# A change to a kernel

A Trainium2 kernel in Tile. Each change is traced through the code before it is run; then its result is given, and at the end why.

## The inputs

From the reference program:

~~~python
D_MODEL = 1024
BATCH = 1
SEQ = 256
DEPTH = 2
ATTN_HEADS = 16
HEAD_DIM = 64
ATTN_WIDTH = ATTN_HEADS * HEAD_DIM
IDX_HEADS = 8
IDX_DIM = 64
IDX_SCALE = (IDX_HEADS ** -0.5) * (IDX_DIM ** -0.5)
TOPK_MAX = 256
Q_BLOCK = 128
ROPE_THETA = 10000.0
D_INNER = 2 * D_MODEL
SSM_HEAD_DIM = 64
SSM_HEADS = D_INNER // SSM_HEAD_DIM
SSM_GROUPS = 4
HEADS_PER_GROUP = SSM_HEADS // SSM_GROUPS
D_STATE = 128
SSM_CONV = 4
SSM_CHUNK = 256
XBC_WIDTH = D_INNER + 2 * SSM_GROUPS * D_STATE
D_FF = 2816
FFN_CONV = 3
EPS = 1e-6
SPLITS = (ATTN_WIDTH, ATTN_WIDTH, ATTN_WIDTH, IDX_HEADS * IDX_DIM, IDX_DIM, IDX_HEADS,
          D_INNER, XBC_WIDTH, SSM_HEADS, D_MODEL, D_MODEL)
IN_WIDTH = sum(SPLITS)
SPLIT_POINTS = tuple(int(v) for v in np.cumsum(SPLITS)[:-1])
DEPTH_2 = 1
N_HEADS = D_MODEL // HEAD_DIM
N_MOBA = N_HEADS // 4
N_FOX = (N_HEADS - N_MOBA) // 2
N_DIL = N_HEADS - N_MOBA - N_FOX
N_ALIBI = N_MOBA + N_DIL
MOBA_BLOCK = 256
MOBA_TOPK = 3
MOBA_QCHUNK = 32
def setup_inputs(seed=0):
    out = dict(first_inputs(seed))
    for name, value in second_inputs(seed + 1).items():
        if name != "x":
            out[name + "_2"] = value
    return out
def setup_inputs(seed=0):
    import zlib
    import numpy as np
    out = dict(_drawn_inputs(seed))
    spreads = {}
    factors = {'q_norm_g': 7.449,
     'k_norm_g': 7.283,
     'ssm_conv_b': 8.0,
     'd_skip': 3.242,
     'ffn_conv_b': 8.0,
     'attn_norm_2': 2.978,
     'q_gain_2': 6.313,
     'k_gain_2': 6.254,
     'out_gain_2': 4.468,
     'mlp_norm_2': 3.542}
    for name, (base, spread) in spreads.items():
        noise = np.random.default_rng([zlib.crc32(name.encode()), seed]).standard_normal(out[name].shape)
        drawn = base * np.exp(spread * noise) if base else spread * noise
        out[name] = __import__('jax').numpy.asarray(drawn.astype(out[name].dtype))
    for name, factor in factors.items():
        out[name] = (out[name] * factor).astype(out[name].dtype)
    return out
~~~

## The kernel

This version passes the check below. Parts that the changes do not touch are left out, as marked.

~~~python
from contextlib import ExitStack
import numpy as np
import concourse.bass as bass
import concourse.tile as tile
from concourse import mybir
from concourse._compat import with_exitstack
F32 = mybir.dt.float32
F32R = mybir.dt.float32r
I32 = mybir.dt.int32
AF = mybir.ActivationFunctionType
OP = mybir.AluOpType
AX = mybir.AxisListType
P = 128
T = 256
TS = T + 2
D = 1024
KD = 8
HEADS = 16
HD = 64
IDX_HEADS = 8
# ... lines 21 to 27 left out
NEG = -1e30
# ... lines 29 to 42 left out
def block_stack(ctx: ExitStack, tc: tile.TileContext, A, out, dbg=None):
    nc = tc.nc
    pool = ctx.enter_context(tc.tile_pool(name="sb", bufs=1))
    psum = ctx.enter_context(tc.tile_pool(name="ps", bufs=1, space=bass.MemoryType.PSUM))
    def sb(shape, tag, dtype=F32, bufs=1):
        return pool.tile(list(shape), dtype, tag=tag, name=tag, bufs=bufs)
# ... lines 49 to 51 left out
    def ps_acc():
        wide["n"] += 1
        return ps_sd() if wide["on"] and wide["n"] % 2 else ps_mm()
    def ps_sd():
        return psum.tile([P, 512], F32, tag="sd", name="sd", bufs=4)
    V, S, G, TE = nc.vector, nc.scalar, nc.gpsimd, nc.tensor
    def show(name, ap):
        if dbg is not None and name in dbg:
            nc.gpsimd.dma_start(dbg[name], ap)
    def bc(ap, shape):
        return ap.broadcast_to(list(shape))
    kc = sb([P, 704], "kc")
    nc.sync.dma_start(kc, A["consts"])
    ident = kc[:, 0:128]
    tri_ones = kc[:, 128:384]
    cneg = kc[:, 384:640]
    ones = kc[:, 256:384]
    inv_freq = kc[:, 640:672]
    onehot = kc[0:64, 672:704]
# ... lines 71 to 87 stand in the diff
        y = sb([P, n], f"rsq{n}", F32, 5 if n > 2 else 2)
        G.tensor_tensor(y, v, nhalf[:, 0:n], op=OP.pow)
        return y
    def log1p_exp(u, shape, tag):
        a = sb(shape, tag + "a")
# ... lines 93 to 95 left out
        S.activation(a, a, AF.Exp, scale=-1.0)
        V.tensor_scalar(z, a, 2.0, None, op0=OP.add)
        V.reciprocal(z, z)
        V.tensor_tensor(z, a, z, op=OP.mult)
        V.tensor_tensor(a, z, z, op=OP.mult)
# ... lines 101 to 103 left out
        V.scalar_tensor_tensor(q, q, 1.0, z, op0=OP.add, op1=OP.mult)
# ... lines 105 to 125 left out
        V.tensor_scalar(half, ang, 0.5, None, op0=OP.mult)
        V.tensor_tensor(x2, half, half, op=OP.mult)
# ... lines 128 to 135 left out
        V.scalar_tensor_tensor(ps_, ps_, 1.0, half, op0=OP.add, op1=OP.mult)
# ... lines 137 to 141 left out
        V.scalar_tensor_tensor(sin, pc_, 1.0, ps_, op0=OP.add, op1=OP.mult)
        V.tensor_scalar(sin, sin, 2.0, None, op0=OP.mult)
        V.tensor_tensor(cos, ps_, ps_, op=OP.mult)
# ... lines 145 to 167 left out
    S.activation(ctmp, cact, AF.Tanh, scale=0.5)
    V.scalar_tensor_tensor(cact, ctmp, 1.0, cact, op0=OP.add, op1=OP.mult)
    class Stream:
        def __init__(self, ap):
            self.ap, self.at = ap, 0
# ... lines 173 to 185 left out
        V.tensor_tensor(lo, src, hi.bitcast(F32), op=OP.subtract)
    def cm(ws, n_tiles, kt_n, xh, xl, evac):
        total, at = n_tiles * kt_n, 0
        acc = None
        while at < total:
            nb = min(16, total - at)
            raw = ws.load(nb * 128)
            for h0 in range(0, nb, 8):
                hb = min(8, nb - h0)
                wh, wl = split(raw[:, h0 * 128:(h0 + hb) * 128], hb * 128)
                for b in range(hb):
                    n, k = divmod(at, kt_n)
                    if k == 0:
                        acc = ps_acc()[:, 0:T]
                    w = slice(b * 128, b * 128 + 128)
                    TE.matmul(acc, wh[:, w], xh(k), start=k == 0, stop=False)
                    TE.matmul(acc, wh[:, w], xl(k), start=False, stop=False)
                    TE.matmul(acc, wl[:, w], xh(k), start=False, stop=k == kt_n - 1)
                    if k == kt_n - 1:
                        evac(n, acc)
                    at += 1
                yield
    def tm(ws, width, xh, xl, evac):
        raw = ws.load(8 * width)
        acc = ps_mm()[:, 0:2 * width].rearrange("p (t n) -> p t n", t=2)
# ... lines 211 to 223 left out
    def first(ws, items, xh, xl, evacs):
        total = sum(i[1] for i in items)
        per = min(KD, 2048 // total)
        part = max(1, 1024 // total)
        acc = [ps_acc() for _ in items]
        for k0 in range(0, KD, per):
            raw = ws.load(per * total)
            for k1 in range(0, per, part):
                m = min(part, per - k1)
                wh, wl = split(raw[:, k1 * total:(k1 + m) * total], m * total)
                for j in range(m):
                    k = k0 + k1 + j
                    o = j * total
                    for a, it in zip(acc, items):
                        w = slice(o, o + it[1])
                        o += it[1]
                        if it[0] == "c":
# ... lines 241 to 243 left out
                            TE.matmul(a[0:it[1], c], wl[:, w], xh(k)[:, c], start=False, stop=k == KD - 1)
                            continue
                        for t in range(2):
# ... lines 247 to 250 left out
                            TE.matmul(b, xh(k)[:, tk], wl[:, w], start=False, stop=k == KD - 1 and t == 1)
                yield
        for a, it, ev in zip(acc, items, evacs):
            ev(a[0:it[1]] if it[0] == "c" else a[:, 0:2 * it[1]].rearrange("p (t n) -> p t n", t=2))
    def weave(dense, side):
# ... lines 256 to 258 left out
        for g, _ in dense:
            for _ in g:
                done += 1
                while at < len(side) and at * n < done * len(side):
                    side[at]()
                    at += 1
                background()
# ... lines 266 to 271 stand in the diff
            n += 1
            background()
            while items and items[0][0] <= n:
                items.pop(0)[1]()
        for i in items:
            i[1]()
# ... lines 278 to 282 left out
    def defer(steps, f):
        later.append([steps, f])
    def background():
        for d in later:
            d[0] -= 1
        while later and later[0][0] <= 0:
            later.pop(0)[1]()
        tick["n"] += 1
        if ada_work and tick["n"] >= tick["per"]:
            tick["n"] -= tick["per"]
            ada_work.pop(0)()
# ... lines 294 to 298 left out
    def ada_steps(l, tags=None):
        ws = Stream(A[f"ada{l}"])
        mod, gain = mods[l], gains[l]
        def step(i):
            def f():
                raw = sb([P, 2, 1024], tags[i], bufs=1) if tags else sb([P, 2, 1024], "raw", bufs=RAW)
                nc.sync.dma_start(raw.rearrange("p a b -> p (a b)"), ws.ap[:, i * 2048:(i + 1) * 2048])
                for j in range(2):
                    n = i + 8 * j if i < 8 else 2 * i + j
                    V.scalar_tensor_tensor(raw[:, j], raw[:, j], 0.5, cact, op0=OP.mult, op1=OP.mult,
                                           accum_out=mod[:, n:n + 1])
                if i < 8:
                    m, b_ = [x.rearrange("p (a b) -> p a b", b=8)[:, :, i] for x in (mod[:, 0:16], par[l][:, 0:16])]
                    V.tensor_tensor(m, m, b_, op=OP.add)
                    V.scalar_tensor_tensor(gain[:, i:i + 1], mod[:, 8 + i:9 + i], 1.0, pcol(l, "norm1_g")[:, i:i + 1],
                                           op0=OP.add, op1=OP.mult)
                    return
                s = slice(2 * i, 2 * i + 2)
                V.tensor_tensor(mod[:, s], mod[:, s], par[l][:, s], op=OP.add)
                if 16 <= i < 20:
                    c = 2 * i - 32
                    V.scalar_tensor_tensor(gain[:, 8 + c:10 + c], mod[:, s], 1.0, pcol(l, "norm2_g")[:, c:c + 2],
                                           op0=OP.add, op1=OP.mult)
# ... lines 322 to 329 stand in the diff
            S.activation(sq, x, AF.Square)
            if self.seen == 1:
                self.acc = sq
            elif self.seen < self.n:
# ... lines 334 to 355 stand in the diff
        def __init__(self):
            self.h = sb([P, KD, T], "H0", F32R)
            self.l = sb([P, KD, T], "H1", F32R)
        def add(self, k, rows, gain, shift):
            a = sb([P, T], "t1k", bufs=9)
            V.scalar_tensor_tensor(a, xT[:, k], gain[:, k:k + 1], rows, op0=OP.mult, op1=OP.mult)
            if shift is None:
                split_act(a, self.h[:, k], self.l[:, k])
                return
            S.activation(self.h[:, k], a, AF.Identity, bias=shift[:, k:k + 1])
            V.scalar_tensor_tensor(self.l[:, k], a, shift[:, k:k + 1], self.h[:, k].bitcast(F32),
                                   op0=OP.add, op1=OP.subtract)
        def all(self, rows, gain, shift):
            for k in range(KD):
                self.add(k, rows, gain, shift)
        def parts(self):
            return (lambda k: self.h[:, k]), (lambda k: self.l[:, k])
    class Scaled(Normed):
        def __init__(self, tags):
            self.h = sb([P, KD, TS], tags[0], F32R)
            self.l = sb([P, KD, TS], tags[1], F32R)
        def add(self, k, gain, shift):
            h, l = self.h[:, k], self.l[:, k]
            S.activation(h[:, 0:T], xT[:, k], AF.Copy, scale=gain[:, k:k + 1])
            V.scalar_tensor_tensor(l[:, 0:T], xT[:, k], gain[:, k:k + 1], h[:, 0:T].bitcast(F32),
                                   op0=OP.mult, op1=OP.subtract)
            if shift is not None:
# ... lines 383 to 392 stand in the diff
                S.activation(u, u, AF.Identity, bias=b)
            ev(n, u)
        return f
    def transpose_heads(src, dst, n_pairs):
        def f():
            pt = ps_sd()
            for j in range(n_pairs):
                for t in range(2):
                    TE.transpose(pt[:, j * T + t * P: j * T + (t + 1) * P], src[:, t, j * P:(j + 1) * P], ident)
            for j in range(n_pairs):
                S.copy(dst(j), pt[:, j * T:(j + 1) * T])
        defer(3, f)
    def rope(acc, nh, ct, st, res):
# ... lines 406 to 408 left out
        t2 = sb([P, 2, 256], "rp2", bufs=2)[:, :, 0:w].rearrange("p t (h d) -> p t h d", d=HD)
        def tab(x, lo, hi):
            return bc(x[:, :, lo:hi].unsqueeze(2), [P, 2, nh, hi - lo])
        V.tensor_tensor(t1, a4, tab(ct, 0, 64), op=OP.mult)
# ... lines 413 to 415 left out
    def head_rstd(acc, nh, tok=None):
        w = nh * HD
        sq = sb([P, 2, 256], "rp2", bufs=2)[:, :, 0:w]
        if tok is None:
            S.activation(sq, acc, AF.Square)
        else:
            for t in range(2):
                S.activation(sq[:, t], acc[:, t], AF.Square, scale=tok[:, t:t + 1])
        v = sb([P, 2 * nh], "hv", bufs=2)
        V.tensor_reduce(v, sq.rearrange("p t (h d) -> p (t h) d", d=HD), AX.X, OP.add)
        V.tensor_scalar(v, v, 1.0 / HD, EPS, op0=OP.mult, op1=OP.add)
        y = rsqrt(v, 2 * nh)
        if tok is not None:
            V.tensor_tensor(y.rearrange("p (t h) -> p t h", t=2), y.rearrange("p (t h) -> p t h", t=2),
                            bc(tok.unsqueeze(2), [P, 2, nh]), op=OP.mult)
        return y
    def by_head(dst, src, r, nh):
        V.tensor_tensor(dst.rearrange("p t (h d) -> p t h d", d=HD),
                        src.rearrange("p t (h d) -> p t h d", d=HD),
                        bc(r.rearrange("p (t h) -> p t h", t=2).unsqueeze(3), [P, 2, nh, HD]), op=OP.mult)
    def softmax_steps(p, qt, kt, v, logits, o_evac):
        st = {}
        def scores():
            pr = sb([P, 2, 384], "P0", bufs=2)
            nm = sb([P, 4], "nm", bufs=3)
            sm = sb([P, 4], "smx", bufs=3)
            for j in range(2):
                sc = ps_sd()
# ... lines 444 to 457 left out
        def turned():
# ... lines 459 to 461 left out
            pb = ps_sd()
            for j in range(2):
                TE.transpose(pa[:, j * P:(j + 1) * P], pr[:, j, 0:P], ident)
            for i in range(2):
                for j in range(2):
                    TE.transpose(pb[:, (i * 2 + j) * P:(i * 2 + j + 1) * P],
                                 pr[:, j, P + i * P:2 * P + i * P], ident)
            S.copy(pts[:, 0].rearrange("p j n -> p (j n)"), pa[:, 0:T])
            S.copy(pts[:, 1:3].rearrange("p i j n -> p (i j n)"), pb)
            st["pts"] = pts
        def values():
            pts = st["pts"]
            po = ps_sd()
            for j in range(2):
                h = 2 * p + j
                rows_ = slice(j * HD, (j + 1) * HD)
                hc = slice(h * HD, (h + 1) * HD)
                TE.matmul(po[rows_, 0:P], v[:, 0, hc], pts[:, 0, j], start=True, stop=True)
                TE.matmul(po[rows_, P:T], v[:, 0, hc], pts[:, 1, j], start=True, stop=False)
                TE.matmul(po[rows_, P:T], v[:, 1, hc], pts[:, 2, j], start=False, stop=True)
            o_evac(p, po[:, 0:T])
        return [scores, turned, values]
    def lo_tiles(n, tags):
        big = [sb([P, KD, T], g_, F32R) for g_ in tags]
# ... lines 486 to 488 left out
    def first_layer(l, norm, scaled):
        ws = Stream(A[f"w{l}"])
        mod, gain = mods[l], gains[l]
        rw = rows[:, l * 192:(l + 1) * 192]
        g1h = sb([P, 8], "g1h")
        nd = Normed()
        hh, hl = nd.parts()
        oa = None
        def ev_ga(n, acc):
            nonlocal oa
            if oa is None:
                oa = sb([P, KD, T], "O")
            S.activation(oa[:, n], acc, AF.Tanh, scale=0.5)
        if scaled is None:
            steps = ada_steps(0, ["S0", "S1", "M", "O", "B2", "B3", "S0", "S1"])
            g = first(ws, [("c", P, T)] * 4, hh, hl, [lambda acc, n=n: ev_ga(n, acc[:, 0:T]) for n in range(4)])
            for k in range(KD):
                steps[k]()
                nd.add(k, norm.rows, gain[:, 0:8], mod[:, 0:8])
                if k % 2 == 1:
                    next(g)
            run(g)
            constants()
# ... lines 512 to 520 stand in the diff
        cwh = sb([P, 24, 4], "cwh")
        cbh = sb([P, 24], "cbh")
        V.tensor_scalar(cwh.rearrange("p a b -> p (a b)"), pcol(l, "conv_w"), 0.5, None, op0=OP.mult)
        V.tensor_scalar(cbh, pcol(l, "conv_b"), 0.5, None, op0=OP.mult)
        qc, qs_ = rope_tables(rw[:, 64:128], -0.125, "rq")
# ... lines 526 to 536 left out
            def f(acc):
                r = sb([P, 2, 256], "rp1", bufs=2)
                rope(acc, 4, ic, is_, r)
                transpose_heads(r, lambda p: iqt[:, 2 * i + p], 2)
            return f
        def ev_misc(acc):
# ... lines 543 to 547 left out
            V.tensor_tensor(dtu, acc[:, :, 72:104], bc(rw[:, 0:32].unsqueeze(1), [P, 2, 32]), op=OP.add)
        qr = [None] * 4
        def ev_q(i):
            def f(acc):
                qr[i] = head_rstd(acc, 4)
                x = sb([P, 2, 256], "rp1", bufs=2)
                rope(acc, 4, qc, qs_, x)
                transpose_heads(x, lambda p: qk[2 * i + p], 2)
            return f
        def ev_k(i):
            def f(acc):
                r = head_rstd(acc, 4)
                x = sb([P, 2, 256], "rp1", bufs=2)
                rope(acc, 4, kc_, ks_, x)
                by_head(x, x, r, 4)
                transpose_heads(x, lambda p: qk[8 + 2 * i + p], 2)
            return f
        def ev_v(i):
            def f(acc):
                S.copy(v[:, :, i * 256:(i + 1) * 256], acc)
            return f
# ... lines 569 to 576 left out
        def index_scores(h):
            def f():
                r = slice(h % 2 * HD, (h % 2 + 1) * HD)
                sc = ps_sd()
                TE.matmul(sc[:, 0:P], iqt[r, h // 2, 0:P], ikt[r, 0:P], start=True, stop=True)
                TE.matmul(sc[:, P:384], iqt[r, h // 2, P:T], ikt[r, 0:T], start=True, stop=True)
                rl = sb([P, 384], "rp2", bufs=2)
                S.activation(rl, sc[:, 0:384], AF.Relu)
                for t in range(2):
                    o, w = SPAN[t]
                    prev = cneg[:, T - w:T] if h == 0 else work[t]
                    V.scalar_tensor_tensor(work[t], rl[:, o:o + w], iw[:, t, h:h + 1], prev,
                                           op0=OP.mult, op1=OP.add)
            return f
        def keep(t):
            def f():
                o, w = SPAN[t]
                for _ in range(N_KEEP // 8):
                    m8 = sb([P, 8], "m8", bufs=2)
                    V.max(m8, work[t])
                    V.match_replace(work[t], m8, work[t], TAKEN)
                V.tensor_scalar(work[t], work[t], -2e38, -NEG, op0=OP.is_gt, op1=OP.mult)
                V.tensor_tensor(amask[:, o:o + w], work[t], cneg[:, T - w:T], op=OP.subtract)
            return f
        side = [index_scores(h) for h in range(IDX_HEADS)] + [keep(0), keep(1)]
# ... lines 602 to 607 left out
        def logits(p, t, j, sc, dst, nm, sm):
            o, w = SPAN[t]
            h4 = 2 * p % 4 + j
            V.tensor_tensor_reduce(dst, sc, amask[:, o:o + w], qr[p // 2][:, 4 * t + h4:4 * t + h4 + 1], 3e38,
                                   op0=OP.add, op1=OP.min, accum_out=nm)
            S.activation(dst, dst, AF.Exp, scale=-1.0, bias=nm, accum_out=sm)
        for p in range(8):
            side += softmax_steps(p, qk[p], qk[8 + p], v, logits, o_evac)
        xs = [sb([P, KD, T], f"S{i}") for i in range(2)]
        bcm = sb([P, KD, T], "M")
        def ev_xbc(n, acc):
            ch = n + 16 if n < 8 else n - 8
            dst = bcm[:, n] if n < 8 else xs[ch // 8][:, ch % 8]
            c = sb([P, T], "t1k", bufs=9)
            S.activation(c, acc, AF.Identity, scale=cwh[:, ch, 3:4], bias=cbh[:, ch:ch + 1])
# ... lines 623 to 627 left out
            V.scalar_tensor_tensor(dst, th, 1.0, c, op0=OP.add, op1=OP.mult)
        def ev_z(n, acc):
            th = sb([P, T], "t1k", bufs=9)
            S.activation(th, acc, AF.Tanh, scale=0.5)
            V.scalar_tensor_tensor(th, th, 1.0, acc, op0=OP.add, op1=OP.mult)
            x = xs[n // 8][:, n % 8]
            V.tensor_tensor(x, x, th, op=OP.mult)
        weave([(group(i), 6) for i in range(1, 4)] + [(cm(ws, 24, 8, hh, hl, ev_xbc), 24)], side)
        if l == 0:
            show("amask", amask), show("at0", ath[0].bitcast(F32)), show("xs", xs[0][:, 0])
# ... lines 638 to 640 left out
        core = {}
        def steps_dt():
# ... lines 643 to 647 left out
            S.activation(ae, rw[:, 32:64], AF.Exp)
            a2 = sb([P, 2, 2, 32], "a2")
            for t in range(2):
                for d in range(2):
                    V.scalar_tensor_tensor(a2[:, t, d], dt[:, t], -1.0, ae, op0=OP.mult, op1=OP.mult)
            pc = ps_sd()
            TE.matmul(pc[0:64, 0:T], a2[:, 0].rearrange("p a b -> p (a b)"), tri_ones, start=True, stop=False)
# ... lines 655 to 664 stand in the diff
            ncs = sb([P, 2, 32], "ncs")
            V.tensor_scalar(ncs.rearrange("p a b -> p (a b)"), pn[:, 0:64], -1.0, None, op0=OP.mult)
            core.update(dt=dt, cs2=cs2, ncs=ncs)
        def group_start(g):
            def f():
                pcb = ps_sd()
# ... lines 671 to 677 stand in the diff
                    for j in range(4):
                        c = 4 * g + j
                        TE.transpose(px[:, j * P:(j + 1) * P], xs[c // 8][:, c % 8, t * P:(t + 1) * P], ident)
                    V.tensor_tensor(xd[:, t].rearrange("p (h d) -> p h d", d=HD),
                                    px.rearrange("p (h d) -> p h d", d=HD),
                                    bc(core["dt"][:, t, 8 * g:8 * g + 8].unsqueeze(2), [P, 8, HD]), op=OP.mult)
# ... lines 684 to 722 stand in the diff
        tg = {}
        def ev_gate(n, acc):
            th = sb([P, T], "tg", bufs=3)
            S.activation(th, acc, AF.Tanh, scale=0.5)
# ... lines 727 to 754 stand in the diff
        ml = sb([P, KD, T], "S1", F32R)
        def ev_os(i):
            def f(n, acc):
                k = 2 * i + n
                b = sb([P, T], "t1k", bufs=9)
                V.scalar_tensor_tensor(b, tg[n], 1.0, acc, op0=OP.add, op1=OP.mult)
                G.tensor_tensor(oa[:, k], oa[:, k], b, op=OP.add)
                split_act(oa[:, k], mh[:, k], ml[:, k])
            return f
        for i in range(4):
# ... lines 765 to 771 stand in the diff
            norm.add(xT[:, n])
            sc.add(n, gain[:, 8:16], mod[:, 24:32])
        wide["on"] = True
        run(first(ws, [("c", P, T)] * 4, lambda k: mh[:, k], lambda k: ml[:, k],
                  [lambda acc, n=n: ev_out(n, acc[:, 0:T]) for n in range(4)]))
        run(cm(ws, 4, 8, lambda k: mh[:, k], lambda k: ml[:, k], lambda n, acc: ev_out(n + 4, acc)))
# ... lines 778 to 780 left out
        hh, hl = nd.parts()
# ... lines 782 to 788 left out
        def ev_up(n, acc):
# ... lines 790 to 793 left out
            S.activation(c, acc, AF.Identity, scale=w3[:, 2:3], bias=b_)
# ... lines 795 to 799 left out
                return
            th = sb([P, T], "t1k", bufs=9)
            S.activation(th, c, AF.Tanh)
            V.scalar_tensor_tensor(th, th, 1.0, c, op0=OP.add, op1=OP.mult)
# ... lines 804 to 818 stand in the diff
            norm2.add(xT[:, n])
            if l == 0:
                sc.add(n, gains[1][:, 0:8], mods[1][:, 0:8])
            else:
                sc.add(n, par2[:, 0:8], None)
        pace(2)
        run(cm(ws, 8, 22, lambda k: ph[k], lambda k: pl[k], ev_down))
        show(f"x{l}", xT)
        return norm2, sc
    def second_layer(norm, sc):
# ... lines 829 to 831 left out
        ws = Stream(A["w2"])
        nd = Normed()
        hh, hl = nd.parts()
        qk = [sb([P, T], f"Q{i}") for i in range(16)]
        v = sb([P, 2, 1024], "B2")
        gains = sb([P, 2, 1024], "B3")
# ... lines 838 to 864 stand in the diff
        def ev_g(n, acc):
            S.activation(gf[:, n], acc, AF.Tanh, scale=0.5)
        wide["on"] = False
        gate = {}
        raw = ws.load(48)
        wh, wl = split(raw[:, 0:48], 48)
        def forget_logits():
            acc = ps_sd()[0:6, 0:T]
            for k in range(KD):
                w = slice(6 * k, 6 * k + 6)
                TE.matmul(acc, wh[:, w], hh(k), start=k == 0, stop=False)
                TE.matmul(acc, wh[:, w], hl(k), start=False, stop=False)
                TE.matmul(acc, wl[:, w], hh(k), start=False, stop=k == 7)
            ft = sb([6, T], "t1k", bufs=9)
            S.copy(ft, acc)
            gate["ft"] = ft
        def forget_log():
            pf = ps_sd()
            for t in range(2):
                TE.transpose(pf[:, t * 6:(t + 1) * 6], gate["ft"][:, t * P:(t + 1) * P], ident[0:6, 0:6])
            V.tensor_tensor(fx, pf[:, 0:12].rearrange("p (t h) -> p t h", t=2),
                            bc(rows[:, 384:390].unsqueeze(1), [P, 2, 6]), op=OP.add)
# ... lines 887 to 893 left out
        def forget_sums():
            lf = gate["lf"]
            pc = ps_sd()
            TE.matmul(pc[0:32, 0:T], lf[:, 0], tri_ones, start=True, stop=False)
            TE.matmul(pc[0:32, P:T], lf[:, 1], tri_ones[:, 0:P], start=False, stop=True)
            cum = sb([32, T], "csf")
            S.copy(cum, pc[0:32, 0:T])
            gate["cum"] = cum
        def forget_tables():
            cum = gate["cum"]
            pn = ps_sd()
            for t in range(2):
                TE.transpose(pn[:, t * 32:(t + 1) * 32], cum[:, t * P:(t + 1) * P], ident[0:32, 0:32])
            gate["cumt"] = sb([P, 2, 32], "ncs")
            V.tensor_copy(gate["cumt"].rearrange("p a b -> p (a b)"), pn[:, 0:64])
            gate["mask"] = sb([P, N_FOX, T], "M")
            for h in range(N_FOX):
                pf = ps_sd()
                TE.matmul(pf[:, 0:T], bc(ident[0:32, h:h + 1], [32, P]), cum, start=True, stop=True)
                V.tensor_copy(gate["mask"][:, h], pf[:, 0:T])
        y = sb([P, KD, T], "S0")
        def o_evac(p, po):
            S.copy(y[:, p], po)
        def logits(p):
            def f(p, t, j, sc, dst, nm, sm):
                h = 2 * p + j
                w = SPAN[t][1]
                lo = T - w
                if N_MOBA <= h < N_MOBA + N_FOX:
                    f_ = h - N_MOBA
                    V.scalar_tensor_tensor(dst, sc, gate["cumt"][:, t, f_:f_ + 1], gate["mask"][:, f_, 0:w],
                                           op0=OP.add, op1=OP.subtract)
                    V.tensor_tensor_reduce(dst, dst, cneg[:, lo:T], -1.0, 3e38, op0=OP.add, op1=OP.min, accum_out=nm)
                    S.activation(dst, dst, AF.Exp, scale=-1.0, bias=nm, accum_out=sm)
                    return
                dil = h >= N_MOBA + N_FOX
                slope = SLOPES[h - N_MOBA - N_FOX] if dil else SLOPES[N_DIL + h]
                tab = dist_dil if dil else dist
                V.scalar_tensor_tensor(dst, tab[:, lo:T], slope, sc, op0=OP.mult, op1=OP.add)
                V.tensor_reduce(nm, dst, AX.X, OP.max, negate=True)
                if not dil:
                    S.activation(dst, dst, AF.Exp, bias=nm, accum_out=sm)
                else:
                    S.activation(dst, dst, AF.Exp, bias=nm)
                    V.scalar_tensor_tensor(dst, dst, 1.0, mult_dil[:, lo:T], op0=OP.mult, op1=OP.mult,
                                           accum_out=sm)
            return f
        og = sb([P, KD], "og")
        V.tensor_copy(og, par2[:, 8:16])
        V.tensor_scalar(og[:, 2:5], par2[:, 10:13], 0.5, None, op0=OP.mult)
# ... lines 944 to 960 stand in the diff
                for e in evs:
                    yield from tm(ws, 256, hh, hl, ev_v(i) if e == 2 else ev_qk(i, e))
            yield from cm(ws, 3, 8, hh, hl, ev_g)
        pair = [softmax_steps(p, qk[p], qk[8 + p], v, logits(p), o_evac) for p in range(8)]
        at = {0: (4, 5, 6), 1: (5, 6, 7), 2: (8, 11, 12), 3: (9, 12, 13), 4: (12, 17, 18), 5: (14, 18, 19),
# ... lines 966 to 975 stand in the diff
            norm.add(xT[:, n])
            sc.add(n, par2[:, 16:24], None)
        wide["on"] = True
        run(first(ws, [("c", P, T)] * 4, lambda k: yh[k], lambda k: yl[k],
                  [lambda acc, n=n: ev_out(n, acc[:, 0:T]) for n in range(4)]))
        run(cm(ws, 4, 8, lambda k: yh[k], lambda k: yl[k], lambda n, acc: ev_out(n + 4, acc)))
        show("x2", xT)
        nd = Normed()
        hh, hl = nd.parts()
        ph = pl = None
        def ev_up(n, acc):
            r = sb([P, T], "t1k", bufs=9)
# ... lines 988 to 996 stand in the diff
        run(g)
        run(cm(ws, 28, 8, hh, hl, lambda n, acc: ev_up(n + 4, acc)))
        def ev_down(n, acc):
            V.tensor_tensor(xT[:, n], acc, xT[:, n], op=OP.add)
            nc.scalar.dma_start(out[:, n], xT[:, n])
        run(cm(ws, 8, 32, lambda k: ph[k], lambda k: pl[k], ev_down))
    norm, scaled = Norm(KD, 1.0 / D, True), None
    for k in range(KD):
        norm.add(xT[:, k])
    nc.sync.dma_start(par[0], A["par0"])
    for l in range(2):
        norm, scaled = first_layer(l, norm, scaled)
    second_layer(norm, scaled)
def _cm(w, tiles=None):
    k, n = w.shape
    b = w.reshape(k // P, P, n // P, P).transpose(1, 2, 0, 3)
    if tiles is not None:
        b = b[:, tiles]
    return b.reshape(P, -1)
def _first(ws):
    return _tm(np.concatenate(ws, axis=1))
def _tm(w):
    return w.reshape(KD, P, -1).transpose(1, 0, 2).reshape(P, -1)
def _cols(v):
    return v.reshape(-1, P).T
def _pack_first(i, l):
    w = i["w_in"][l]
    ga, gm = w[:, 8808:9832], w[:, 9832:10856]
    parts = [_first([ga[:, 128 * n:128 * n + 128] for n in range(4)]), _tm(w[:, 3072:3328]), _tm(w[:, 3328:3584]),
             _tm(np.concatenate([w[:, 3584:3656], w[:, 8776:8808]], axis=1))]
    parts += [_tm(w[:, c + 256 * j:c + 256 * j + 256]) for j in range(4) for c in (0, 1024, 2048)]
    parts += [_cm(w[:, 5704:8776], list(range(16, 24)) + list(range(16)))]
    parts += [_cm(ga, [4, 5, 6, 7]), _cm(i["w_attn_o"][l])]
    parts.append(_cm(w[:, 3656:5704]))
    for j in range(4):
        parts += [_cm(gm, [2 * j, 2 * j + 1]), _cm(i["w_ssm_o"][l], [2 * j, 2 * j + 1])]
    up = i["w_up"][l]
    parts += [_first([i["w_out"][l][:, 128 * n:128 * n + 128] for n in range(4)]), _cm(i["w_out"][l], [4, 5, 6, 7]), _first([up[:, 128 * n:128 * n + 128] for n in (0, 22, 1, 23)]),
              _cm(up, [t for n in range(2, 22) for t in (n, 22 + n)]), _cm(i["w_down"][l])]
    return np.concatenate(parts, axis=1)
def _pack_second(i):
    w = i["w_in_2"][0]
    parts = [_first([w[:, c:c + 256] for c in (0, 1024, 2048)]), _tm(w[:, 3072:3078])]
    parts += [_tm(w[:, 1024 * c + 256 * j:1024 * c + 256 * j + 256])
              for j, cs in ((1, (0, 1)), (2, (0, 1)), (1, (2,)), (3, (0, 1)), (2, (2,)), (3, (2,))) for c in cs]
    up = i["w_up_2"][0]
    parts += [_cm(w[:, 3078:3462]), _first([i["w_out_2"][0][:, 128 * n:128 * n + 128] for n in range(4)]), _cm(i["w_out_2"][0], [4, 5, 6, 7]), _first([up[:, 128 * n:128 * n + 128] for n in range(4)]),
              _cm(up, list(range(4, 32))), _cm(i["w_down_2"][0])]
    return np.concatenate(parts, axis=1)
# ... lines 1046 to 1064 left out
def _layout(i):
# ... lines 1066 to 1071 left out
    rows = []
# ... lines 1073 to 1102 left out
~~~

## The check

Each version is built for the chip and then run in the instruction-level simulator with its race detector on. The run must end, and the outputs must be finite and agree with the reference within bounds. A version can fail by a data race, a semaphore race, a deadlock, NaN or inf, wrong values, a read of memory that it has not written, or a refusal by the build. The simulator fills memory that was never written with NaN and refuses most reads of bytes that still belong to an earlier tile. Tile gives a tile its slot at its first write; tiles of one tag take their slots in the order in which the code first writes them, while other ready work may be reordered; a deadlock over slots is found when the kernel is built.

## Change 1, to the kernel above

~~~diff
--- before.py
+++ after.py
@@ -71,17 +71,12 @@
     par = [sb([P, PCW], f"par{l}") for l in range(2)]
     par2 = sb([P, 24], "par2")
     rows = sb([P, 390], "rows")
-    identr = sb([P, 128], "identr", F32R)
-    maskr = sb([P, 384], "maskr", F32R)
     onehotr = sb([64, 32], "onehotr", F32R)
     def constants():
         nc.sync.dma_start(rows, A["rows"].partition_broadcast(P))
         nc.sync.dma_start(par[1], A["par1"])
         nc.sync.dma_start(par2, A["par2"])
-        V.tensor_copy(identr, ident)
         V.tensor_copy(onehotr, onehot)
-        for o, lo in ((0, 0), (P, P), (T, 0)):
-            V.tensor_scalar(maskr[:, o:o + P], tri_ones[:, lo:lo + P], -1.0, -NEG, op0=OP.add, op1=OP.mult)
     nhalf = sb([P, 8], "nhalf")
     G.memset(nhalf, -0.5)
     def rsqrt(v, n):
@@ -266,6 +261,10 @@
         while at < len(side):
             side[at]()
             at += 1
+    def some(g, n):
+        for _ in range(n):
+            next(g)
+            background()
     def run(g, items=()):
         items, n = list(items), 0
         for _ in g:
@@ -322,8 +321,8 @@
             return f
         return [step(i) for i in range(24)]
     class Norm:
-        def __init__(self, n, inv_n, keep=False):
-            self.n, self.inv_n, self.seen, self.keep = n, inv_n, 0, keep
+        def __init__(self, n, inv_n, keep=False, then=None):
+            self.n, self.inv_n, self.seen, self.keep, self.then = n, inv_n, 0, keep, then
         def add(self, x):
             self.seen += 1
             sq = sb([P, T], "nacc" if self.seen == 1 else "t1k", bufs=2 if self.seen == 1 else 9)
@@ -334,22 +333,32 @@
                 G.tensor_tensor(self.acc, self.acc, sq, op=OP.add)
             if self.seen < self.n:
                 return
+            self.last = sq
+            if self.then is None:
+                self.sums()
+                self.spread()
+                return
+            defer(1, self.sums)
+            defer(2, self.spread)
+        def sums(self):
             ss = ps_sd()
-            for i, a in enumerate((self.acc, sq)):
+            for i, a in enumerate((self.acc, self.last)):
                 for t in range(2):
                     TE.matmul(ss[:, t:t + 1], a[:, t * P:(t + 1) * P], ones[:, 0:1],
                               start=i == 0 and t == 0, stop=i == 1 and t == 1)
             v = sb([P, 2], "nv", bufs=2)
             V.tensor_scalar(v, ss[:, 0:2], self.inv_n, EPS, op0=OP.mult, op1=OP.add)
-            y = rsqrt(v, 2)
-            self.tok = y
+            self.tok = rsqrt(v, 2)
+        def spread(self):
             pb = ps_sd()
             for t in range(2):
-                TE.matmul(pb[:, t * P:(t + 1) * P], bc(y[:, t:t + 1], [P, P]), ident, start=True, stop=True)
+                TE.matmul(pb[:, t * P:(t + 1) * P], bc(self.tok[:, t:t + 1], [P, P]), ident, start=True, stop=True)
             self.rows = pb[:, 0:T]
             if self.keep:
                 self.rows = sb([P, T], "nrows")
                 S.copy(self.rows, pb[:, 0:T])
+            if self.then is not None:
+                self.then(self.rows)
     xT = sb([P, KD, T], "X")
     nc.scalar.dma_start(xT, A["xT"])
     class Normed:
@@ -383,10 +392,10 @@
                 c = bc(shift[:, k:k + 1], [P, 2])
                 V.tensor_copy(h[:, T:TS], c)
                 V.tensor_tensor(l[:, T:TS], c, h[:, T:TS].bitcast(F32), op=OP.subtract)
-    def behind(rows, shifted, ev, n):
+    def behind(norm, shifted, ev, n):
         def f(acc):
             u = sb([P, T], "t1k", bufs=9)
-            V.tensor_tensor(u, acc[:, 0:T], rows, op=OP.mult)
+            V.tensor_tensor(u, acc[:, 0:T], norm.rows, op=OP.mult)
             if shifted:
                 b = sb([P, 1], "sft", bufs=4)
                 V.tensor_copy(b, acc[:, T:T + 1])
@@ -512,9 +521,8 @@
             rotary()
         else:
             g = first(ws, [("c", P, TS)] * 4, *scaled.parts(),
-                      [behind(norm.rows, True, ev_ga, n) for n in range(4)])
-            for _ in range(4):
-                next(g)
+                      [behind(norm, True, ev_ga, n) for n in range(4)])
+            some(g, 4)
             nd.all(norm.rows, gain[:, 0:8], mod[:, 0:8])
             run(g)
         wide["on"] = False
@@ -655,10 +663,9 @@
             TE.matmul(pc[0:64, P:T], a2[:, 1].rearrange("p a b -> p (a b)"), tri_ones[:, 0:P], start=False, stop=True)
             csf = sb([64, T], "csf")
             S.copy(csf, pc[0:64, 0:T])
-            cs2 = sb([64, 384], "cs2", F32R)
-            V.tensor_copy(cs2[:, 0:T], csf)
-            V.tensor_tensor(cs2[32:64, 0:T], csf[32:64], cs2[32:64, 0:T].bitcast(F32), op=OP.subtract)
-            V.tensor_copy(cs2[:, T:384], cs2[:, P:T].bitcast(F32))
+            cs2 = sb([64, T], "cs2", F32R)
+            V.tensor_copy(cs2, csf)
+            V.tensor_tensor(cs2[32:64], csf[32:64], cs2[32:64].bitcast(F32), op=OP.subtract)
             pn = ps_sd()
             for t in range(2):
                 TE.transpose(pn[:, t * 32:(t + 1) * 32], csf[0:32, t * P:(t + 1) * P], ident[0:32, 0:32])
@@ -671,7 +678,8 @@
                 TE.matmul(pcb[:, 0:T], bcm[:, g, 0:P], bcm[:, 4 + g], start=True, stop=True)
                 TE.matmul(pcb[:, T:384], bcm[:, g, P:T], bcm[:, 4 + g, P:T], start=True, stop=True)
                 cb = sb([P, 384], "rp1", bufs=2)
-                S.copy(cb, pcb[:, 0:384])
+                V.tensor_tensor(cb[:, 0:T], pcb[:, 0:T], tri_ones, op=OP.mult)
+                V.tensor_tensor(cb[:, T:384], pcb[:, T:384], tri_ones[:, 0:P], op=OP.mult)
                 xd = sb([P, 2, 512], "PT", bufs=2)
                 for t in range(2):
                     px = ps_sd()
@@ -684,39 +692,45 @@
                 core.update(cb=cb, xd=xd)
             return f
         def pair(c):
-            def f():
+            w = {}
+            def weights():
+                pd = ps_sd()
+                e = sb([P, 2, 384], "P0", bufs=2)
+                for j in range(2):
+                    h = 2 * c + j
+                    p = pd[:, j * T:(j + 1) * T]
+                    TE.matmul(p, bc(onehotr[:, h:h + 1], [64, P]), core["cs2"], start=True, stop=True)
+                    S.activation(e[:, j, 0:T], p, AF.Exp, bias=core["ncs"][:, 0, h:h + 1])
+                    S.activation(e[:, j, T:384], p[:, P:T], AF.Exp, bias=core["ncs"][:, 1, h:h + 1])
+                V.scalar_tensor_tensor(e, e, 1.0, bc(core["cb"].unsqueeze(1), [P, 2, 384]), op0=OP.min, op1=OP.mult)
+                w["w"], w["xd"] = e, core["xd"]
+            def product():
                 py = ps_sd()
                 for j in range(2):
                     h = 2 * c + j
-                    pd = ps_sd()
-                    TE.matmul(pd[:, 0:384], bc(onehotr[:, h:h + 1], [64, P]), core["cs2"], start=True, stop=False)
-                    TE.matmul(pd[:, 0:384], identr, maskr, start=False, stop=True)
-                    e = sb([P, 384], "rp2", bufs=2)
-                    S.activation(e[:, 0:T], pd[:, 0:T], AF.Exp, bias=core["ncs"][:, 0, h:h + 1])
-                    S.activation(e[:, T:384], pd[:, T:384], AF.Exp, bias=core["ncs"][:, 1, h:h + 1])
-                    w = e
-                    V.tensor_tensor(w, e, core["cb"], op=OP.mult)
                     r = slice(j * HD, (j + 1) * HD)
                     hc = slice((h % 8) * HD, (h % 8 + 1) * HD)
-                    TE.matmul(py[r, 0:T], core["xd"][:, 0, hc], w[:, 0:T], start=True, stop=False)
-                    TE.matmul(py[r, P:T], core["xd"][:, 1, hc], w[:, T:384], start=False, stop=True)
+                    TE.matmul(py[r, 0:T], w["xd"][:, 0, hc], w["w"][:, j, 0:T], start=True, stop=False)
+                    TE.matmul(py[r, P:T], w["xd"][:, 1, hc], w["w"][:, j, T:384], start=False, stop=True)
                 x = xs[c // 8][:, c % 8]
                 V.scalar_tensor_tensor(x, x, pcol(l, "d_skip")[:, c:c + 1], py[:, 0:T], op0=OP.mult, op1=OP.add)
-            return f
+            return weights, product
+        def group_items(g):
+            a, b = zip(*[pair(c) for c in range(4 * g, 4 * g + 4)])
+            return [group_start(g), a[0], a[1], b[0], a[2], b[1], a[3], b[2], b[3]]
         def group_end(g):
-            def f():
-                tiles = [xs[c // 8][:, c % 8] for c in range(4 * g, 4 * g + 4)]
-                nm = Norm(4, 0.25 / 512)
-                for x in tiles:
-                    nm.add(x)
-                pb = nm.rows
+            def then(rows):
                 if g % 2 == 0:
                     yl.append(sb([P, KD, T], ("B2", "B3")[g // 2], F32R))
                 for c in range(4 * g, 4 * g + 4):
                     x = xs[c // 8][:, c % 8]
-                    V.scalar_tensor_tensor(x, x, gs[:, c:c + 1], pb, op0=OP.mult, op1=OP.mult)
+                    V.scalar_tensor_tensor(x, x, gs[:, c:c + 1], rows, op0=OP.mult, op1=OP.mult)
                     yh.append(sb([P, T], f"Q{c}", F32R))
                     split_act(x, yh[c], yl[c // 8][:, c % 8])
+            def f():
+                nm = Norm(4, 0.25 / 512, then=then)
+                for c in range(4 * g, 4 * g + 4):
+                    nm.add(xs[c // 8][:, c % 8])
             return f
         gs = sb([P, 16], "gs")
         V.tensor_scalar(gs, pcol(l, "ssm_g"), 0.5, None, op0=OP.mult)
@@ -727,28 +741,16 @@
             tg[n % 2] = th
         def ev_oa(n, acc):
             V.scalar_tensor_tensor(oa[:, n], oa[:, n], 1.0, acc, op0=OP.add, op1=OP.mult)
-        side = [steps_dt]
-        for g in range(2):
-            side += [group_start(g)] + [pair(c) for c in range(4 * g, 4 * g + 4)]
+        side = [steps_dt] + group_items(0) + group_items(1)
         ada_work.extend(ada_steps(l)[8:24])
         if l == 0:
             ada_work.extend(ada_steps(1)[0:8])
         pace(3.4 if l == 0 else 3.6)
         weave([(cm(ws, 4, 8, hh, hl, lambda n, acc: ev_ga(4 + n, acc)), 4),
                (cm(ws, 8, 8, lambda k: ath[k], lambda k: atl[k], ev_oa), 8)], side)
-        side = []
-        for g in range(2, 4):
-            side += [group_start(g)] + [pair(c) for c in range(4 * g, 4 * g + 4)]
-        zgen = cm(ws, 16, 8, hh, hl, ev_z)
-        for c in range(16):
-            if c % 2 == 0 or c % 8 == 1:
-                side.pop(0)()
-            next(zgen)
-            background()
-            if c % 4 == 3:
-                group_end(c // 4)()
-        for _ in zgen:
-            pass
+        side = group_items(2) + group_items(3)
+        items = [(1 + 14 * i // 17, f) for i, f in enumerate(side)] + [(4 * g + 4, group_end(g)) for g in range(4)]
+        run(cm(ws, 16, 8, hh, hl, ev_z), sorted(items, key=lambda x: x[0]))
         if l == 0:
             show("oa", oa[:, 0]), show("y0", xs[0][:, 0]), show("dt", core["dt"]), show("ncs", core["ncs"])
         mh = sb([P, KD, T], "S0", F32R)
@@ -765,7 +767,7 @@
             run(cm(ws, 2, 8, hh, hl, ev_gate))
             run(cm(ws, 2, 16, lambda k: yh[k], lambda k: yl[k // 8][:, k % 8], ev_os(i)))
         V.tensor_scalar(g1h, mod[:, 16:24], 0.5, None, op0=OP.mult)
-        norm = Norm(KD, 1.0 / D, True)
+        norm = Norm(KD, 1.0 / D, True, lambda r: None)
         sc = Scaled(("M", "O"))
         def ev_out(n, acc):
             V.scalar_tensor_tensor(xT[:, n], acc, g1h[:, n:n + 1], xT[:, n], op0=OP.mult, op1=OP.add)
@@ -804,15 +806,14 @@
             V.tensor_tensor(th, th, val[0], op=OP.mult)
             split_act(th, ph[i], pl[i])
         pace(1e9)
-        g = first(ws, [("c", P, TS)] * 4, *sc.parts(), [behind(norm.rows, True, ev_up, n) for n in range(4)])
-        for _ in range(4):
-            next(g)
+        g = first(ws, [("c", P, TS)] * 4, *sc.parts(), [behind(norm, True, ev_up, n) for n in range(4)])
+        some(g, 4)
         nd.all(norm.rows, gain[:, 8:16], mod[:, 24:32])
         ph = hi_tiles(22, ("M",))
         pl = lo_tiles(22, ("B2", "B3", "S0"))
         run(g)
         run(cm(ws, 40, 8, hh, hl, lambda n, acc: ev_up(n + 4, acc)))
-        norm2 = Norm(KD, 1.0 / D, True)
+        norm2 = Norm(KD, 1.0 / D, True, lambda r: None)
         sc = Scaled(("S1", "O"))
         def ev_down(n, acc):
             V.scalar_tensor_tensor(xT[:, n], acc, mod[:, 40 + n:41 + n], xT[:, n], op0=OP.mult, op1=OP.add)
@@ -838,27 +839,26 @@
         nc.sync.dma_start(gains, A["gains2"].partition_broadcast(P))
         V.tensor_scalar(gains[:, 0], gains[:, 0], 0.125, None, op0=OP.mult)
         fx = sb([P, 2, 6], "fx")
-        def ev_qk(i, which, tok=None):
+        def ev_qk(i, which, late=None):
             def f(acc):
-                r = head_rstd(acc, 4, tok)
+                r = head_rstd(acc, 4, late and late.tok)
                 x = sb([P, 2, 256], "rp1", bufs=2)
                 V.tensor_tensor(x, acc, bc(gains[:, which, i * 256:(i + 1) * 256].unsqueeze(1), [P, 2, 256]),
                                 op=OP.mult)
                 by_head(x, x, r, 4)
                 transpose_heads(x, lambda p: qk[8 * which + 2 * i + p], 2)
             return f
-        def ev_v(i, tok=None):
+        def ev_v(i, late=None):
             def f(acc):
                 dst = v[:, :, i * 256:(i + 1) * 256]
-                if tok is None:
+                if late is None:
                     S.copy(dst, acc)
                     return
                 for t in range(2):
-                    S.activation(dst[:, t], acc[:, t], AF.Copy, scale=tok[:, t:t + 1])
-            return f
-        g = first(ws, [("t", 256)] * 3, *sc.parts(), [ev_qk(0, 0, norm.tok), ev_qk(0, 1, norm.tok), ev_v(0, norm.tok)])
-        for _ in range(8):
-            next(g)
+                    S.activation(dst[:, t], acc[:, t], AF.Copy, scale=late.tok[:, t:t + 1])
+            return f
+        g = first(ws, [("t", 256)] * 3, *sc.parts(), [ev_qk(0, 0, norm), ev_qk(0, 1, norm), ev_v(0, norm)])
+        some(g, 8)
         nd.all(norm.rows, par2[:, 0:8], None)
         run(g)
         gf = sb([P, 3, T], "O")
@@ -944,17 +944,18 @@
         yh = [None] * KD
         yl = [None] * KD
         def group_norm(a, b):
-            def f():
-                nm = Norm(b - a, 1.0 / (128 * (b - a)))
+            def then(rows):
                 for k in range(a, b):
-                    nm.add(y[:, k])
-                for k in range(a, b):
-                    V.scalar_tensor_tensor(y[:, k], y[:, k], og[:, k:k + 1], nm.rows, op0=OP.mult, op1=OP.mult)
+                    V.scalar_tensor_tensor(y[:, k], y[:, k], og[:, k:k + 1], rows, op0=OP.mult, op1=OP.mult)
                     if a == 2:
                         V.scalar_tensor_tensor(y[:, k], gf[:, k - 2], 1.0, y[:, k], op0=OP.add, op1=OP.mult)
                     yh[k] = sb([P, T], f"Q{k}", F32R)
                     yl[k] = sb([P, T], f"Q{8 + k}", F32R)
                     split_act(y[:, k], yh[k], yl[k])
+            def f():
+                nm = Norm(b - a, 1.0 / (128 * (b - a)), then=then)
+                for k in range(a, b):
+                    nm.add(y[:, k])
             return f
         def group_steps():
             for i, evs in ((1, (0, 1)), (2, (0, 1)), (1, (2,)), (3, (0, 1)), (2, (2,)), (3, (2,))):
@@ -966,10 +967,10 @@
               6: (18, 19, 20), 7: (19, 20, 21)}
         items = [(at[p][i], pair[p][i]) for p in range(8) for i in range(3)]
         items += [(1, forget_logits), (2, forget_log), (4, forget_sums), (5, forget_tables),
-                  (9, group_norm(0, 2)), (21, group_norm(2, 5)), (22, group_norm(5, 8))]
+                  (9, group_norm(0, 2)), (19, group_norm(2, 5)), (21, group_norm(5, 8))]
         run(group_steps(), sorted(items, key=lambda x: x[0]))
         show("y2", y)
-        norm = Norm(KD, 1.0 / D, True)
+        norm = Norm(KD, 1.0 / D, True, lambda r: None)
         sc = Scaled(("S1", "O"))
         def ev_out(n, acc):
             V.tensor_tensor(xT[:, n], acc, xT[:, n], op=OP.add)
@@ -988,9 +989,8 @@
             S.activation(r, acc, AF.Relu)
             G.tensor_tensor(r, r, r, op=OP.mult)
             split_act(r, ph[n], pl[n])
-        g = first(ws, [("c", P, T)] * 4, *sc.parts(), [behind(norm.rows, False, ev_up, n) for n in range(4)])
-        for _ in range(4):
-            next(g)
+        g = first(ws, [("c", P, T)] * 4, *sc.parts(), [behind(norm, False, ev_up, n) for n in range(4)])
+        some(g, 4)
         nd.all(norm.rows, par2[:, 16:24], None)
         ph = hi_tiles(32, ("S0", "S1"))
         pl = lo_tiles(32, ("B2", "B3", "M", "O"))
~~~

### Trace

1. The diff, in order.
- Tiles `identr` and `maskr` and their writers go; `onehotr` stays.
- `some(g, n)` adds a `background()` after each `next(g)`.
- `Norm` splits into `sums` and `spread`, deferred by 1 and 2 ticks when `then` is given. Tags: `nacc`, `t1k`, `nv`, `rsq2`, `nrows`, PSUM `sd`.
- `behind`, `ev_qk`, `ev_v` take the Norm object and read `.rows` or `.tok` late.
- `cs2` shrinks to [64, 256].
- `cb` is masked on VectorE.
- `pair` splits into `weights` and `product`, with `e` in tag `P0`; `group_items` interleaves them.
- `group_end` and `group_norm` put their tails into `then`.
- The z loop becomes `run` with timed items; `group_norm` items move from 21 and 22 to 19 and 21.

2. Removed constants. The printed users of `identr` and `maskr` were the one mask matmul and the writers, and both go. Left-out lines cannot be checked. `onehotr` is still written in `constants()` and read in `weights`.

3. Are `.rows` and `.tok` set before they are read at a layer boundary? `ev_down(7)` calls `norm2.add`, which defers `sums` at 1 and `spread` at 2. The generator then yields, and `run` calls `background()`: counts 0 and 1, so `sums` runs. The next layer's `some(g, 4)` does one `next(g)` and `background()`, and `spread` runs. For four items of 128, total is 512, per 4, part 2, so there are exactly 4 yields, and the evacuations come only in the later `run(g)`. `nd.all(norm.rows, ...)` follows `some`. In the second layer total is 768, per 2, part 1: 8 yields, matching `some(g, 8)`. `late.tok` is read at evacuation. The same trip covers `ev_out(7)`. The first Norm has `then=None` and runs at once, as layer 0 needs for `norm.rows`.

4. Can an older entry in `later` block `sums`? Only the head is tested. Printed `transpose_heads` entries have count 3, but the last Q/K ones come from `i=3`, followed by further `tm` and `cm` steps. At the layer boundaries nothing printed defers ahead, so there is no blocking.

5. Do extra ticks or the z rewrite starve `ada_work`? The z loop had 16 backgrounds and has 16 now (128 blocks, 8 per yield). `some` only adds ticks: four under `pace(1e9)`, the others with `ada_work` drained or nearly so. Counting layer 0: 12 + 16 + 24 + 8 = 60 ticks before the up-projection, unchanged. The own steps are produced no later than before.

6. z schedule: is each `product` ahead of `ev_z` of the same tile? `ev_z(c)` runs between yield c and yield c+1, so `product(c)` needs n ≤ c. The 18 side items get n = 1 + 14i//17. Group 2: b for c=8 is i=3, n=3; c=9 i=5, n=5; c=10 i=7, n=6; c=11 i=8, n=7. Group 3: start i=9, n=8; c=12 i=12, n=10; c=13 i=14, n=12; c=14 i=16, n=14; c=15 i=17, n=15. The tightest, 14 and 15, run after yields 14 and 15 and before `ev_z(14)` and `ev_z(15)`. All hold. `group_end(g)` at 4g+4 follows `ev_z(4g+3)`.

7. The last group end runs at n=16 with the generator finished. Who makes `yh[12..15]`? The first gate `cm(ws, 2, 8, ...)` yields twice: tick one `sums`, tick two `spread` and `then`. Next comes `cm(ws, 2, 16, lambda k: yh[k], ...)`, so the list has 16 entries. `mh` and `ml` share tags `S0`, `S1` with `xs`, but their first write is in `ev_os`, later than that `then`. `yl` gets its entries at g=0 and g=2 in FIFO order.

8. Second layer: nine `tm`; the final item times suit 21 yields, two per `tm` plus three for `cm(ws, 3, 8, ...)`, although `tm`'s yields are left out. `group_norm(2,5)` at 19 follows values of p=4 (18); its `then` lands in background 21, after `ev_g(2)`, which precedes that yield, so `gf` is written. `group_norm(5,8)` at 21 sorts stably after pair 7's `values` at 21. Its `sums` and `spread` fall in the out-projection: after chunk k=0,1 and after chunk k=2,3. Chunk k=4,5 is the first to read `yh[5]`; it exists by then. `yh[2..4]` came at background 21. If `tm` yielded fewer, leftovers would be run at the end, which the printed lines cannot settle.

9. Slots over `sd` (4). During that out-projection `wide["on"]` makes two of four accumulators `sd`; they are held until k=7. `ss` and `pb` take the two others, and each frees through VectorE alone. No cycle. In `weights`/`product` the order a0, a1, b0, a2, b1, a3, b2, b3 keeps at most two `P0` tiles alive against bufs=2, with b0 freeing before a2. `self.last` holds one of nine `t1k` for one tick; at most a few others are written meanwhile. `w["xd"]` and `core["cb"]` are bound inside their own group, and the next `group_start` follows b3.

10. PSUM in `weights`. `pd` has two 256-column halves of one bank; j=1's `start=True` clears the bank's bits. Does that hurt j=0? Its group is finished in one matmul, and the Trainium skill's PSUM page says only bits are cleared, not data. ScalarE reads of half 0 beside the TensorE write of half 1 share a bank; both are accesses to one tile, which Tile serialises by bank. Both operands are F32R, with 256 columns.

11. `cs2[32:64] = csf[32:64] - cs2[32:64]`: both inputs start at partition 32, one quadrant, and hi/lo rows are as before. `cb`: one PSUM and one SBUF input, legal. Mask layout: `tri_ones` is triangle then ones, since `ones = kc[:, 256:384]`; the second block uses `tri_ones[:, 0:P]`. These equal the old `maskr` pieces.

12. Exponentials without the mask. Below the diagonal (column before row) cs[n] − cs[s] is positive, so `e` may be large and even inf when decay over up to 127 steps passes 88. Does it reach an output? `op0=OP.min` with 1.0 turns any value, inf included, into at most 1, then multiplies by the zero in `cb`: 0, not NaN. On allowed positions the exponent is ≤ 0 apart from rounding, so the clamp is neutral. Whether inf occurs at all depends on `a_log` and dt bias values that are left out; the stated check requires finite outputs, which this gives. It remains the one exposed spot.

13. The `scalar_tensor_tensor` operand `bc(core["cb"].unsqueeze(1), [P, 2, 384])` matches `e`'s [P, 2, 384], both in SBUF at partition 0. In place over the same indices is safe.

14. Weighing: ordering, slots and masks close on printed lines. The riskiest new access is `yh[5]` in the out-projection, closed by `defer(2, self.spread)` and the chunk of two k per yield. The residual risk is inf in `e` counted as a fault on the way, then `tm`'s unseen yields. The forecast is a pass.

Verdict before the run: it passes the check (chance of passing: 72 in 100).

### Result

The version produced NaN or inf.

~~~text
NonfiniteError: dt.float32@sd_3161_set:[[512, 128], [1, 256]]_acted has 349 nonfinite elements, 1.0650634765625%
~~~

## Trying a fix

Step 12 names it. `sd_3161` with `[1, 256]` is a 256-column read of `pd`, and `acted` points to the `AF.Exp` of `p`: 349 of 32768 elements, 1.065 percent, overflow. `OP.min` comes too late for the check, so the exponent has to be capped before the exponential.

~~~diff
--- before.py
+++ after.py
@@ -701,6 +701,8 @@
                     p = pd[:, j * T:(j + 1) * T]
                     TE.matmul(p, bc(onehotr[:, h:h + 1], [64, P]), core["cs2"], start=True, stop=True)
-                    S.activation(e[:, j, 0:T], p, AF.Exp, bias=core["ncs"][:, 0, h:h + 1])
-                    S.activation(e[:, j, T:384], p[:, P:T], AF.Exp, bias=core["ncs"][:, 1, h:h + 1])
+                    V.tensor_scalar(e[:, j, 0:T], p, core["ncs"][:, 0, h:h + 1], 0.0, op0=OP.add, op1=OP.min)
+                    V.tensor_scalar(e[:, j, T:384], p[:, P:T], core["ncs"][:, 1, h:h + 1], 0.0,
+                                    op0=OP.add, op1=OP.min)
+                    S.activation(e[:, j], e[:, j], AF.Exp)
                 V.scalar_tensor_tensor(e, e, 1.0, bc(core["cb"].unsqueeze(1), [P, 2, 384]), op0=OP.min, op1=OP.mult)
                 w["w"], w["xd"] = e, core["xd"]
~~~

VectorE adds the bias and caps the sum at 0, so every exponential lies between 0 and 1; allowed positions change only by rounding, and `cb` zeroes the rest. No tile, tag or lifetime is added, and `pd` still has one evacuating engine. The risks are a `tensor_scalar` with one pointer and one immediate scalar, a form not printed elsewhere, and a second fault in the retimed norms that the early stop hid. Both weigh less than the closed overflow. Chance of passing: 82 in 100.

The patched version passed the check.

The run confirms that no inf or NaN is left and that the outputs agree with the reference; it does not show what a chip would do, as the patched version was not run on one. The patch cures the overflow and orders nothing more than the data needs. It gives up Exp's fused bias: VectorE now adds it. `OP.min` with 1.0 stays, though the capped exponent leaves it almost nothing to do.

## Why change 1 failed

The check lists "NaN or inf" as a failure of its own beside finite outputs, and the message shows that it is applied to an activation's result. An inf must therefore be avoided where Exp writes it, even if a later instruction erases it.

Before the change, `TE.matmul(pd[:, 0:384], identr, maskr, start=False, stop=True)` protected these lines: it added −1e30 on the masked positions, so Exp gave 0.

By the code's arithmetic min(inf, 1) times 0 is 0, so a chip would likely get the right sums from the failing version too.

The trace in hindsight. Step 12 reached the right instruction and closed it wrongly. It saw that `e` "may be large and even inf", then passed it because `op0=OP.min` and the zeros in `cb` make the product finite, adding "the stated check requires finite outputs". That assumed that only outputs are examined, although the check lists "NaN or inf" among the failures without limiting it to outputs.

The printed code also hinted at the overflow. The removed mask of −1e30 stood before Exp, and a clamp to 1.0 matters only where exponents are positive, apart from rounding. On masked positions the difference of two cs values spans up to 127 steps of dt times `ae`, so an average of about 0.7 a step is enough to overflow.

Step 14 did name this as the first residual risk, yet still forecast a pass. The z schedule of step 6 and the bank reasoning of step 10 hold. The patched version changes neither and passed.

To carry over. When a change moves a causal mask from before an exponential to after it, bound the exponent on the masked positions, because this check rejects an inf in the intermediate even when a later min and a zero factor would erase it.
